# Ordering of the in-place z gate on the Scalar engine in the SSD layers: semaphore wait and final-step schedule

A Trainium2 kernel in raw Bass, reviewed for correctness before it was run.

## The reference

~~~python
import math
import jax, jax.numpy as jnp
from jax import lax
import numpy as np
D_MODEL = 1024
BATCH = 1
SEQ = 256
DEPTH = 4
GRID_W = 64
CTX_LEN = 256
N_MIXERS = 3
N_A = (DEPTH + 2) // 3
N_B = (DEPTH + 1) // 3
N_C = DEPTH // 3
SSM_EXPAND = 2
SSM_D_INNER = SSM_EXPAND * D_MODEL
SSM_HEAD_DIM = 64
SSM_HEADS = SSM_D_INNER // SSM_HEAD_DIM
SSM_STATE = 128
SSM_GROUPS = 8
SSM_CONV = 5
SSM_CHUNK = 128
SSM_BC_DIM = SSM_GROUPS * SSM_STATE
SSM_CONV_DIM = SSM_D_INNER + 2 * SSM_BC_DIM
SSM_IN_DIM = SSM_D_INNER + SSM_CONV_DIM + 2 * SSM_HEADS
ATTN_HEADS = 16
ATTN_KV_HEADS = 4
ATTN_HEAD_DIM = 64
ATTN_WIDTH = ATTN_HEADS * ATTN_HEAD_DIM
ATTN_KV_WIDTH = ATTN_KV_HEADS * ATTN_HEAD_DIM
ATTN_IN_DIM = ATTN_WIDTH + 2 * ATTN_KV_WIDTH + ATTN_WIDTH
ATTN_Q_BLOCK = 128
ROPE_THETA = 10000.0
POOL_WIDTH = 2 * D_MODEL
POOL_WINDOWS = (2, 4, 8, 16)
POOL_GROUPS = len(POOL_WINDOWS)
POOL_GROUP_DIM = POOL_WIDTH // POOL_GROUPS
DEEPNORM_ALPHA = (2 * DEPTH) ** 0.25
DEEPNORM_BETA = (8 * DEPTH) ** -0.25
LN_EPS = 1e-5
RMS_EPS = 1e-6
kernel_name = "hybrid_ssd_gqa_pool_flow_backbone"
F32 = jnp.float32
def _layer_norm(x, g, b):
    xf = x.astype(F32)
    mu = jnp.mean(xf, axis=-1, keepdims=True)
    var = jnp.mean(jnp.square(xf - mu), axis=-1, keepdims=True)
    return ((xf - mu) * lax.rsqrt(var + LN_EPS)).astype(x.dtype) * g + b
def _rms_norm(x, g):
    xf = x.astype(F32)
    return (xf * lax.rsqrt(jnp.mean(xf * xf, axis=-1, keepdims=True) + RMS_EPS)).astype(x.dtype) * g
def _dwconv_centred(u, w, b):
    pad = w.shape[0] // 2
    out = lax.conv_general_dilated(u, w[:, None, :], window_strides=(1,), padding=[(pad, pad)],
                                   dimension_numbers=('NWC', 'WIO', 'NWC'),
                                   feature_group_count=u.shape[-1])
    return out + b
def _axial_rope(n_tokens, dtype):
    rows = n_tokens // GRID_W
    row_ids = jnp.repeat(jnp.arange(rows), GRID_W).astype(F32)
    col_ids = jnp.tile(jnp.arange(GRID_W), rows).astype(F32)
    half = ATTN_HEAD_DIM // 2
    inv = ROPE_THETA ** (-jnp.arange(0, half, 2, dtype=F32) / half)
    ang = jnp.concatenate([row_ids[:, None] * inv, col_ids[:, None] * inv], axis=-1)
    return jnp.cos(ang).astype(dtype), jnp.sin(ang).astype(dtype)
def _apply_rope(x, cos, sin):
    x1, x2 = jnp.split(x, 2, axis=-1)
    c = cos[None, :, None, :]
    s = sin[None, :, None, :]
    return jnp.concatenate([x1 * c - x2 * s, x2 * c + x1 * s], axis=-1)
def _ssd_scan(xh, dt, a, bm, cm, h0):
    bsz, n_tok, n_heads, p_dim = xh.shape
    n_chunks = n_tok // SSM_CHUNK
    rep = n_heads // bm.shape[2]
    def to_chunks(t):
        return jnp.moveaxis(t.reshape((bsz, n_chunks, SSM_CHUNK) + t.shape[2:]), 1, 0)
    xs = (to_chunks(xh.astype(F32)), to_chunks(dt), to_chunks(bm.astype(F32)), to_chunks(cm.astype(F32)))
    lower = jnp.tril(jnp.ones((SSM_CHUNK, SSM_CHUNK), dtype=bool))
    def step(h, inp):
        xc, dtc, bc, cc = inp
        bc = jnp.repeat(bc, rep, axis=2)
        cc = jnp.repeat(cc, rep, axis=2)
        cum = jnp.cumsum(dtc * a, axis=1)
        seg = cum[:, :, None, :] - cum[:, None, :, :]
        decay = jnp.exp(jnp.where(lower[None, :, :, None], seg, -jnp.inf))
        xdt = xc * dtc[..., None]
        scores = jnp.einsum('blhn,bshn->blsh', cc, bc) * decay
        y = jnp.einsum('blsh,bshp->blhp', scores, xdt)
        y = y + jnp.einsum('blhn,bhpn->blhp', cc * jnp.exp(cum)[..., None], h)
        tail = jnp.exp(cum[:, -1:, :] - cum)
        h_new = h * jnp.exp(cum[:, -1, :])[:, :, None, None] + \
            jnp.einsum('bshn,bshp->bhpn', bc * tail[..., None], xdt)
        return h_new, y
    h_final, ys = lax.scan(step, h0, xs)
    y = jnp.moveaxis(ys, 0, 1).reshape(bsz, n_tok, n_heads, p_dim)
    return y, h_final
def _mamba_mixer(hx, hc, w_in, conv_w, conv_b, dt_bias, a_log, d_skip, norm_g, w_out, compute_ctx):
    def project(h):
        bsz, n_tok = h.shape[:2]
        zxbcdt = h @ w_in
        z, xbc, dt = jnp.split(zxbcdt, [SSM_D_INNER, SSM_D_INNER + SSM_CONV_DIM], axis=-1)
        xbc = jax.nn.silu(_dwconv_centred(xbc, conv_w, conv_b))
        xs, bm, cm = jnp.split(xbc, [SSM_D_INNER, SSM_D_INNER + SSM_BC_DIM], axis=-1)
        xs = xs.reshape(bsz, n_tok, SSM_HEADS, SSM_HEAD_DIM)
        bm = bm.reshape(bsz, n_tok, SSM_GROUPS, SSM_STATE)
        cm = cm.reshape(bsz, n_tok, SSM_GROUPS, SSM_STATE)
        dt = jax.nn.softplus(dt.reshape(bsz, n_tok, 2, SSM_HEADS).astype(F32) + dt_bias.astype(F32))
        return z, xs, bm, cm, dt
    a = -jnp.exp(a_log.astype(F32))
    zc, xc, bc, cc, dtc = project(hc)
    zx, xx, bx, cx, dtx = project(hx)
    h0 = jnp.zeros((hx.shape[0], SSM_HEADS, SSM_HEAD_DIM, SSM_STATE), F32)
    flip = lambda t: jnp.flip(t, axis=1)
    yc_f, sc_f = _ssd_scan(xc, dtc[:, :, 0], a[0], bc, cc, h0)
    yx_f, _ = _ssd_scan(xx, dtx[:, :, 0], a[0], bx, cx, sc_f)
    yc_b, sc_b = _ssd_scan(flip(xc), flip(dtc[:, :, 1]), a[1], flip(bc), flip(cc), h0)
    yx_b, _ = _ssd_scan(flip(xx), flip(dtx[:, :, 1]), a[1], flip(bx), flip(cx), sc_b)
    def finish(y_f, y_b_rev, xs, z):
        bsz, n_tok = xs.shape[:2]
        y = (y_f + flip(y_b_rev)).astype(xs.dtype) + xs * d_skip[:, None]
        y = y.reshape(bsz, n_tok, SSM_D_INNER)
        return _rms_norm(y * jax.nn.silu(z), norm_g) @ w_out
    out_x = finish(yx_f, yx_b, xx, zx)
    out_c = finish(yc_f, yc_b, xc, zc) if compute_ctx else None
    return out_x, out_c
def _attn_mixer(hx, hc, w_in, q_norm_g, k_norm_g, w_out, cos, sin, compute_ctx):
    n_rep = ATTN_HEADS // ATTN_KV_HEADS
    scale = ATTN_HEAD_DIM ** -0.5
    def project(h):
        bsz, n_tok = h.shape[:2]
        q, k, v, g = jnp.split(h @ w_in, [ATTN_WIDTH, ATTN_WIDTH + ATTN_KV_WIDTH,
                                          ATTN_WIDTH + 2 * ATTN_KV_WIDTH], axis=-1)
        q = _rms_norm(q.reshape(bsz, n_tok, ATTN_HEADS, ATTN_HEAD_DIM), q_norm_g)
        k = _rms_norm(k.reshape(bsz, n_tok, ATTN_KV_HEADS, ATTN_HEAD_DIM), k_norm_g)
        v = v.reshape(bsz, n_tok, ATTN_KV_HEADS, ATTN_HEAD_DIM)
        return q, k, v, g
    def attend(q, k, v):
        bsz, nq = q.shape[:2]
        qg = q.reshape(bsz, nq, ATTN_KV_HEADS, n_rep, ATTN_HEAD_DIM)
        s = jnp.einsum('bqkgd,bskd->bkgqs', qg, k).astype(F32) * scale
        p = jax.nn.softmax(s, axis=-1).astype(v.dtype)
        o = jnp.einsum('bkgqs,bskd->bqkgd', p, v)
        return o.reshape(bsz, nq, ATTN_WIDTH)
    qc, kc, vc, gc = project(hc)
    qx, kx, vx, gx = project(hx)
    qx = _apply_rope(qx, cos, sin)
    kx = _apply_rope(kx, cos, sin)
    k_all = jnp.concatenate([kc, kx], axis=1)
    v_all = jnp.concatenate([vc, vx], axis=1)
    bsz, n_tok = hx.shape[:2]
    n_blk = n_tok // ATTN_Q_BLOCK
    q_blocks = jnp.moveaxis(qx.reshape(bsz, n_blk, ATTN_Q_BLOCK, ATTN_HEADS, ATTN_HEAD_DIM), 1, 0)
    ox = lax.map(lambda qb: attend(qb, k_all, v_all), q_blocks)
    ox = jnp.moveaxis(ox, 0, 1).reshape(bsz, n_tok, ATTN_WIDTH)
    out_x = (ox * jax.nn.silu(gx)) @ w_out
    out_c = (attend(qc, kc, vc) * jax.nn.silu(gc)) @ w_out if compute_ctx else None
    return out_x, out_c
def _centred_mean_minus_self(u, window):
    bsz, n_tok, ch = u.shape
    lo_off = window // 2
    hi_off = window - 1 - lo_off
    cs = jnp.concatenate([jnp.zeros((bsz, 1, ch), F32), jnp.cumsum(u.astype(F32), axis=1)], axis=1)
    t = jnp.arange(n_tok)
    lo = jnp.clip(t - lo_off, 0, n_tok)
    hi = jnp.clip(t + hi_off + 1, 0, n_tok)
    win_sum = jnp.take(cs, hi, axis=1) - jnp.take(cs, lo, axis=1)
    cnt = (hi - lo).astype(F32)
    return (win_sum / cnt[None, :, None]).astype(u.dtype) - u
def _pool_mixer(hx, hc, w_in, group_w, layer_scale, w_out, compute_ctx):
    def branch(h):
        bsz, n_tok = h.shape[:2]
        u, z = jnp.split(h @ w_in, 2, axis=-1)
        parts = jnp.split(u, POOL_GROUPS, axis=-1)
        pooled = jnp.stack([_centred_mean_minus_self(p, w) for p, w in zip(parts, POOL_WINDOWS)],
                           axis=-2)
        mixed = jnp.einsum('btgi,gio->btgo', pooled, group_w).reshape(bsz, n_tok, POOL_WIDTH)
        return ((mixed * layer_scale) * jax.nn.silu(z)) @ w_out
    out_x = branch(hx)
    out_c = branch(hc) if compute_ctx else None
    return out_x, out_c
def setup_inputs(seed: int = 0) -> dict:
    key = jax.random.key(seed)
    ks = jax.random.split(key, 26)
    nrm = lambda k, shape, s: jax.random.normal(k, shape, F32) * s
    dt0 = jnp.exp(jax.random.uniform(ks[10], (N_A, 2, SSM_HEADS), F32, math.log(1e-3), math.log(1e-1)))
    return {
        "x": nrm(ks[0], (BATCH, SEQ, D_MODEL), 1.0),
        "c": nrm(ks[1], (BATCH, D_MODEL), 1.0),
        "ctx": nrm(ks[2], (BATCH, CTX_LEN, D_MODEL), 1.0),
        "c_ctx": nrm(ks[3], (D_MODEL,), 1.0),
        "mod_w": nrm(ks[4], (DEPTH, D_MODEL, 3 * D_MODEL), 0.5 * D_MODEL ** -0.5),
        "mod_b": nrm(ks[5], (DEPTH, 3 * D_MODEL), 0.02),
        "ln_g": 1.0 + nrm(ks[6], (DEPTH, D_MODEL), 0.02),
        "ln_b": nrm(ks[7], (DEPTH, D_MODEL), 0.02),
        "ssm_w_in": nrm(ks[8], (N_A, D_MODEL, SSM_IN_DIM), D_MODEL ** -0.5),
        "ssm_conv_w": nrm(ks[9], (N_A, SSM_CONV, SSM_CONV_DIM), SSM_CONV ** -0.5),
        "ssm_conv_b": nrm(ks[11], (N_A, SSM_CONV_DIM), 0.02),
        "ssm_dt_bias": dt0 + jnp.log(-jnp.expm1(-dt0)),
        "ssm_a_log": jnp.log(jax.random.uniform(ks[12], (N_A, 2, SSM_HEADS), F32, 1.0, 16.0)),
        "ssm_d": 1.0 + nrm(ks[13], (N_A, SSM_HEADS), 0.1),
        "ssm_norm_g": 1.0 + nrm(ks[14], (N_A, SSM_D_INNER), 0.02),
        "ssm_w_out": nrm(ks[15], (N_A, SSM_D_INNER, D_MODEL), DEEPNORM_BETA * SSM_D_INNER ** -0.5),
        "attn_w_in": nrm(ks[16], (N_B, D_MODEL, ATTN_IN_DIM), D_MODEL ** -0.5),
        "attn_q_norm": 1.0 + nrm(ks[17], (N_B, ATTN_HEAD_DIM), 0.02),
        "attn_k_norm": 1.0 + nrm(ks[18], (N_B, ATTN_HEAD_DIM), 0.02),
        "attn_w_out": nrm(ks[19], (N_B, ATTN_WIDTH, D_MODEL), DEEPNORM_BETA * ATTN_WIDTH ** -0.5),
        "pool_w_in": nrm(ks[20], (N_C, D_MODEL, 2 * POOL_WIDTH), D_MODEL ** -0.5),
        "pool_group_w": nrm(ks[21], (N_C, POOL_GROUPS, POOL_GROUP_DIM, POOL_GROUP_DIM), POOL_GROUP_DIM ** -0.5),
        "pool_scale": 1.0 + nrm(ks[22], (N_C, POOL_WIDTH), 0.05),
        "pool_w_out": nrm(ks[23], (N_C, POOL_WIDTH, D_MODEL), DEEPNORM_BETA * POOL_WIDTH ** -0.5),
    }
def reference(x, c, ctx, c_ctx, mod_w, mod_b, ln_g, ln_b,
              ssm_w_in, ssm_conv_w, ssm_conv_b, ssm_dt_bias, ssm_a_log, ssm_d, ssm_norm_g, ssm_w_out,
              attn_w_in, attn_q_norm, attn_k_norm, attn_w_out,
              pool_w_in, pool_group_w, pool_scale, pool_w_out):
    n_tok = x.shape[1]
    cos, sin = _axial_rope(n_tok, x.dtype)
    sc = jax.nn.silu(c)
    scc = jax.nn.silu(c_ctx)
    for i in range(DEPTH):
        kind = i % N_MIXERS
        j = i // N_MIXERS
        compute_ctx = i < DEPTH - 1
        shift_x, scale_x, gate_x = jnp.split((sc @ mod_w[i] + mod_b[i])[:, None, :], 3, axis=-1)
        shift_c, scale_c, gate_c = jnp.split(scc @ mod_w[i] + mod_b[i], 3, axis=-1)
        hx = x * (1.0 + scale_x) + shift_x
        hc = ctx * (1.0 + scale_c) + shift_c
        if kind == 0:
            out_x, out_c = _mamba_mixer(hx, hc, ssm_w_in[j], ssm_conv_w[j], ssm_conv_b[j], ssm_dt_bias[j],
                                        ssm_a_log[j], ssm_d[j], ssm_norm_g[j], ssm_w_out[j], compute_ctx)
        elif kind == 1:
            out_x, out_c = _attn_mixer(hx, hc, attn_w_in[j], attn_q_norm[j], attn_k_norm[j], attn_w_out[j],
                                       cos, sin, compute_ctx)
        else:
            out_x, out_c = _pool_mixer(hx, hc, pool_w_in[j], pool_group_w[j], pool_scale[j], pool_w_out[j],
                                       compute_ctx)
        x = _layer_norm(DEEPNORM_ALPHA * x + gate_x * out_x, ln_g[i], ln_b[i])
        if compute_ctx:
            ctx = _layer_norm(DEEPNORM_ALPHA * ctx + gate_c * out_c, ln_g[i], ln_b[i])
    return x
_drawn_inputs = setup_inputs
def setup_inputs(seed=0):
    import zlib
    import numpy as np
    out = dict(_drawn_inputs(seed))
    spreads = {}
    factors = {'ctx': 8.0,
     'c_ctx': 5.769,
     'mod_b': 6.225,
     'ssm_conv_b': 8.0,
     'ssm_d': 8.0,
     'ssm_norm_g': 8.0,
     'attn_w_in': 4.707,
     'attn_q_norm': 8.0,
     'attn_k_norm': 8.0,
     'attn_w_out': 4.848,
     'pool_scale': 8.0}
    for name, (base, spread) in spreads.items():
        noise = np.random.default_rng([zlib.crc32(name.encode()), seed]).standard_normal(out[name].shape)
        drawn = base * np.exp(spread * noise) if base else spread * noise
        out[name] = __import__('jax').numpy.asarray(drawn.astype(out[name].dtype))
    for name, factor in factors.items():
        out[name] = (out[name] * factor).astype(out[name].dtype)
    return out
~~~

## The kernel before

This version failed with a data race:

~~~text
RaceCondition: Single-core race (core 0)
WRITE(ys) without proper synchronization with prior op READ(ys) which is Activation instruction #376, but this WRITE is only synchronized with Activation instructions through #373.
Prior Instruction I-2088 : ACT Activation wait:S[g0_d0]>=14 out=[dt.float32@y_set:[[1024, 128], [1, 512]]] in=[dt.float32@ys_set+7168:[[8192, 128], [1, 512]], 0, dt.float32@dskc_set+14:[[16, 128], [1, 1]], 0] func=ActivationFunctionType.Copy  update:S[dx_a0]++1
Current Instruction I-2091 : ACT Activation wait:S[z_p0]>=22 out=[dt.float32@ys_set+7168:[[8192, 128], [1, 512]]] in=[dt.float32@ps_set+1024:[[4096, 128], [1, 512]], 0, 1, 0] func=ActivationFunctionType.Silu  update:S[z_a0]++1
~~~

Parts that the change does not touch are left out, as marked.

~~~python
import math
def backbone(nc, ins, out, depth=4):
    import concourse.bass as bass
    from concourse import mybir
    from contextlib import ExitStack
    F32, F32R = mybir.dt.float32, mybir.dt.float32r
    ACT, ALU = mybir.ActivationFunctionType, mybir.AluOpType
    ds = bass.ds
    D = ins["x"].shape[2]
    KT = D // 128
    NT = 4
    TOK = NT * 128
    SEG = TOK // 2
    DI = ins["ssm_norm_g"].shape[1]
    HEADS = ins["ssm_d"].shape[1]
    GRP = 8
    HG = HEADS // GRP
    PH = DI // HEADS
    GW = HG * PH
    BCW = GRP * 128
    DEEP = 4
    ALPHA = float((2 * DEEP) ** 0.25)
    LN_EPS, RMS_EPS = 1e-5, 1e-6
    UNIT = 1024
    RS, WS = 4, 4
    NH, NKV, HD = 16, 4, 64
    AW, KVW = NH * HD, NKV * HD
    PW = ins["pool_w_out"].shape[1]
    PGW = PW // 4
    WINDOWS = (2, 4, 8, 16)
    MOD_PARTS = 3
    MODS_AT = (0, 2, 4, 7, 12)
    ctx = ExitStack()
    def sb(name, shape, dt=F32, at=ctx):
        return at.enter_context(nc.sbuf_tensor(name, shape, dt))
    def sem(name):
        return ctx.enter_context(nc.semaphore(name))
# ... lines 38 to 72 left out
    BT = sb("BT", [128, NT, 128], at=mam)
# ... lines 74 to 81 left out
    SGW = 104
# ... lines 83 to 101 left out
    PADL, UW = 8, 8 + SEG + 8
# ... lines 103 to 114 left out
    ps = ctx.enter_context(nc.psum_tensor("ps", [128, 8, 512], F32))
    bank = [ps[:, b, :] for b in range(8)]
    pair = [ps[:, 2 * n:2 * n + 2, :].rearrange("p b n -> p (b n)") for n in range(4)]
    gate_dram = nc.dram_tensor("gate_scratch", (DEEP, 2 * KT, 128), F32, kind="Internal").ap()
    ec_dram = nc.dram_tensor("ec_scratch", (HEADS, 3, SEG), F32, kind="Internal").ap()
    cum_dram = nc.dram_tensor("cum_scratch", (GRP, 2, HG, TOK), F32, kind="Internal").ap()
# ... lines 121 to 143 left out
    EARLY = {1: [("k", 0, 0), ("k", 0, 1), ("v", 0, 0)],
# ... lines 145 to 149 left out
    W_PLACED = set()
# ... lines 151 to 165 left out
    MOD_SUMS = [[(0, 0, 8), (1, 0, 8), (2, 0, 4), (2, 4, 8)],
# ... lines 167 to 169 left out
    HEAD_SUMS, HEAD_UNITS = 2, 16
# ... lines 171 to 229 left out
    W_OF = {key: n for n, (key, _) in enumerate(w_units)}
    R_OF = {key: r for key, r in w_units}
    IS_EARLY = {(L, *key): u for L in EARLY for u, key in enumerate(EARLY[L])}
    IS_LATE = {(depth - 1, "out", chunks(depth - 1) - 2 + u, 0): u for u in range(2)}
    ring = [key for key, _ in w_units if key not in IS_EARLY and key not in IS_LATE]
    RING_OF = {key: n for n, key in enumerate(ring)}
    M_OF = {key: n for n, (key, _) in enumerate(m_units)}
    MR_OF = {key: r for key, r in m_units}
# ... lines 238 to 270 left out
    LOADS = []
    for r, (kind, n, key) in enumerate(items):
        LOADS.append((LOADS[r - RS] if r >= RS else 0) + 16 * len(load_item(key, 0)))
    SSD_PE = ("dt_p cum_p x_p bc_p z_p t1_p st_p scan_p ss_p out_p acc_p")
    SSD_ACT = ("dt_a turned_a tap_a silu_a exp_a cbdt_a sq_a yhi_a z_a dx_a")
    SSD_DVE = ("dt_d cbm_d tap_d seg_d w_d m_d h_d y_d g0_d ylo_d")
    SSD_POOL = ("xw_g wa_g sq_g")
    NORM_COUNTS = {"gate_p": 1, "gate_a": 1, "gate_stored": 16, "gate_loaded": 32, "ln_loaded": 32, "u_d": 5, "xhat_d": 1, "rms_d": 1, "rms_g": 1,
                   "ab_d": 4, "stat_g": 1, "turn_p": 2, "hf_a": 2, "hhi_a": 1, "hlo_d": 1, "resid_d": 2}
    PER_TILE = ("u_d", "xhat_d", "stat_g", "turn_p", "hf_a", "hhi_a", "hlo_d", "resid_d")
    HEAD_COUNTS = {"turn_p": 8, "hf_a": 4, "hhi_a": 4, "hlo_d": 4, "ab_d": 2}
# ... lines 282 to 469 left out
        return 6 * i - 2 + (k if i < GRP else k - 4)
    def proj_bank(i, k):
        return bank[proj_index(i, k) % 4]
    def proj_bank_free(eng, L, i, k):
        s = lay[L]
        n = proj_index(i, k) - 4
        if n < 0:
            if k == 3:
                eng.wait_ge(s["dt_a"], 1)
            return
        j, kind = (0, n) if n < 4 else divmod(n + 2, 6)
        if kind < 4:
            eng.wait_ge(s["tap_d"], 16 * j + 4 * kind + 4)
        else:
            eng.wait_ge(s["z_a"], 2 * (j - 1) + kind - 3)
    def c_of(g):
        return xcc[:, :] if g % 2 else xc[:, 3, :]
    GATE_STEP = 4
    def ssd_project(pe, L, i, k):
        s = lay[L]
        t0 = SEG if last_layer(L) and k >= 3 else 0
        what = ("x", "bc", "z")[k // 2]
        proj_bank_free(pe, L, i, k)
        if i == 0 and k < 2:
            t0 = SEG
        project(pe, proj_bank(i, k), (L, what, i if k < 4 else i - 1), k % 2, s[what + "_p"], t0)
    def pe_turn_inputs(pe, L, g):
        s = lay[L]
        for t in range(3):
            pe.wait_ge(s["silu_a"], 4 * g + t + 1)
            if g:
                pe.wait_ge(s["y_d"], y_done(L, g - 1, ("a3" if not last_layer(L) else "b1", "b1", "c3")[t]))
            if g and last_layer(L):
                pe.wait_ge(s["h_d"], 5 * g)
            src = ys[:, 2 * g + t, :] if t < 2 else xc[:, 2, :]
            for c in range(NT):
                last = pe.transpose(bank[4 + t][:, 128 * c:128 * c + 128], src[:, 128 * c:128 * c + 128],
                                    ident[:, :])
            last.then_inc(s["t1_p"], 1)
        pe.wait_ge(s["silu_a"], 4 * g + 4)
        for c in range(2 if last_layer(L) else 0, NT):
            k = slice(128 * c, 128 * c + 128)
            last = pe.matmul(bank[7][:, k], xc[:, 2, k], c_of(g)[:, k], start=True, stop=True)
        last.then_inc(s["t1_p"], 1)
    def pe_states(pe, L, g, k):
        s = lay[L]
        f, r = ((0, 1), (1, 0), (2, 3))[k]
        pe.wait_ge(s["turned_a"], 3 * g + 3)
        pe.wait_ge(s["xw_g"], 3 * g + k + 1)
        b = bank[(6, 4, 5)[k]]
        pe.matmul(b[:, 0:GW], BT[:, f, :], xw[:, k % 2, 0, :], start=True, stop=True)
        pe.matmul(b[:, GW:2 * GW], BT[:, r, :], xw[:, k % 2, 1, :], start=True, stop=True).then_inc(s["st_p"], 1)
    def pe_intra(pe, L, g, c0, b):
        s = lay[L]
        for c in (c0, c0 + 1):
            pe.wait_ge(s["m_d"], n_chunks(L) * g + c - first_chunk(L) + 1)
            for h in range(HG):
                t, e = divmod(h, 2)
                q = SEG * t + 128 * (c - c0)
                last = pe.matmul(bank[b][PH * e:PH * e + PH, q:q + 128], xT[:, c, PH * h:PH * h + PH],
                                 cum_b[:, c, 0, h, :], start=True, stop=True)
        last.then_inc(s["scan_p"], 1)
    def pe_inter(pe, L, g, b, *states):
        s = lay[L]
        for a, (c, k, d) in enumerate(states):
            for t in range(2):
                q = SEG * t + 128 * a
                last = pe.matmul(bank[b][:, q:q + 128], Hs[:, k, d, 128 * t:128 * t + 128],
                                 c_of(g)[:, 128 * c:128 * c + 128], start=True, stop=True)
        last.then_inc(s["scan_p"], 1)
    def first_chunk(L):
        return 2 if last_layer(L) else 0
    def n_chunks(L):
        return NT - first_chunk(L)
    def pe_scan_ctx(pe, L, g):
        s = lay[L]
        pe.wait_ge(s["cbm_d"], 2 * g + 2)
        if g + 1 == GATE_STEP:
            pe.wait_ge(s["gate_a"], s["base"]["gate_a"] + 1)
        pe_intra(pe, L, g, 0, 7)
        pe.wait_ge(s["h_d"], 5 * g + 3)
        pe_inter(pe, L, g, 4, (0, 0, 1), (1, 0, 0))
    def pe_scan_lat(pe, L, g, mods=None):
        s = lay[L]
        pe.wait_ge(s["h_d"], 5 * g + 5)
        pe_intra(pe, L, g, 2, 5)
        if mods:
            pe.wait_ge(mod_turned, mods_until(mods[0], mods[1] + 1))
        pe_inter(pe, L, g, 6, (2, 1, 0), (3, 2, 0))
        if last_layer(L):
            pe.wait_ge(s["cbm_d"], 2 * g + 2)
            if g + 1 == GATE_STEP:
                pe.wait_ge(s["gate_a"], s["base"]["gate_a"] + 1)
        else:
            pe.wait_ge(s["y_d"], y_done(L, g, "a1"))
        pe_inter(pe, L, g, 7, (2, 2, 1), (3, 1, 1))
    def ssd_pe_step(pe, L, i):
        s = lay[L]
        g = i - 1
        mods = step_sum(L, i)
        units = units_of(*mods) if mods else []
        has_ssd = 1 <= i <= GRP
        if i < GRP:
            ssd_project(pe, L, i, 0)
            if i == 0:
                pe_dt_turn(pe, L)
            if has_ssd:
                pe_turn_inputs(pe, L, g)
            ssd_project(pe, L, i, 1)
            ssd_project(pe, L, i, 2)
            if i == 0:
                ssd_pe_cum(pe, L)
            if has_ssd:
                pe_states(pe, L, g, 0)
                pe_states(pe, L, g, 1)
            if i == GATE_STEP:
                pe.wait_ge(s["cbm_d"], 2 * g + 2)
                pe_gate(pe, L)
            ssd_project(pe, L, i, 3)
            if has_ssd:
                pe_states(pe, L, g, 2)
            if i == 1:
                ssd_project(pe, L, i, 4)
            if i > 1:
                ssd_project(pe, L, i, 4)
            if mods:
                pe.wait_ge(s["h_d"], 5 * g + 1)
                pe_mod_units(pe, *mods, units, 6)
            if has_ssd and not last_layer(L):
                pe_scan_ctx(pe, L, g)
            if has_ssd:
                ssd_project(pe, L, i, 5)
                pe_scan_lat(pe, L, g, mods)
            return
        ssd_project(pe, L, GRP, 4)
        pe_turn_inputs(pe, L, g)
        ssd_project(pe, L, GRP, 5)
        pe_states(pe, L, g, 0)
        pe_states(pe, L, g, 1)
        pe_states(pe, L, g, 2)
        if last_layer(L):
            stage_pair(pe, L, 0)
            pe_scan_lat(pe, L, g)
            stage_pair(pe, L, 2)
            stage_pair(pe, L, 4)
            return
        if mods:
            pe.wait_ge(s["h_d"], 5 * g + 1)
            pe_mod_units(pe, *mods, units[:2], 6)
        pe_scan_ctx(pe, L, g)
        stage_a(pe, L, 0)
        if mods:
            pe_mod_units(pe, *mods, units[2:], 6)
        stage_a(pe, L, 1, (0, 1))
        pe_scan_lat(pe, L, g, mods)
        stage_a(pe, L, 1, (2, 3))
    def pe_sum_squares(pe, L):
        s = lay[L]
        pe.wait_ge(s["sq_g"], 2 * GRP + 1)
        pe.wait_ge(s["g0_d"], 2 * GRP)
        for tt in out_tiles(L):
            last = pe.matmul(bank[6][:, tt:tt + 1], sqs[:, 1, 128 * tt:128 * tt + 128], ones[:, 0:1],
                             start=True, stop=True)
        last.then_inc(s["ss_p"], 1)
    def ssd_act_step(act, L, i):
        s = lay[L]
        g = i - 1
        t0 = SEG if last_layer(L) else 0
        has_in, has_ssd = i < GRP, 1 <= i <= GRP
        first, nc = first_chunk(L), n_chunks(L)
        def first_tap(k):
            if k == 3:
                if i >= 2:
                    act.wait_ge(s["scan_p"], scan_done(L, i - 2, "it3"))
                dst, a = c_of(i), t0
            else:
                if g >= 0 and k == 2:
                    act.wait_ge(s["t1_p"], 4 * g + 4)
                dst, a = xc[:, k, :], 0
            what = "x" if k < 2 else "bc"
            act.wait_ge(s[what + "_p"], 3 * i + 1 + 2 * (k % 2))
            act.activation(dst[:, a:], proj_bank(i, k)[:, a:], ACT.Identity, scale=gp[:, i, 6 * k + 2:6 * k + 3],
                           bias=gp[:, i, 6 * k + 5:6 * k + 6]).then_inc(s["tap_a"], 1)
        def silu(k):
            act.wait_ge(s["tap_d"], 16 * i + 4 * k + 4)
            d = c_of(i)[:, t0:] if k == 3 else xc[:, k, :]
            if L == 0 and i == 0 and k == 0:
                act.wait_ge(mod_summed, HEAD_UNITS)
            act.activation(ys[:, 2 * i + k, :] if k < 2 else d, d, ACT.Silu).then_inc(s["silu_a"], 1)
        def dx():
            if g:
                act.wait_ge(s["g0_d"], 2 * g)
            else:
                act.wait_ge(s["dt_d"], DT_D.index("sg") + 1)
                act.wait_ge(s["cum_stored"], 32)
            for t in range(2):
                act.activation(y[:, t, t0:], ys[:, 2 * g + t, t0:], ACT.Copy,
                               scale=dskc[:, 2 * g + t:2 * g + t + 1]).then_inc(s["dx_a"], 1)
        def z_silu(n, t):
            act.wait_ge(s["z_p"], 3 * n + 1 + 2 * t)
            act.activation(ys[:, 2 * n + t, t0:], proj_bank(n + 1, 4 + t)[:, t0:], ACT.Silu).then_inc(s["z_a"], 1)
        def turned():
            for t in range(3):
                act.wait_ge(s["t1_p"], 4 * g + t + 1)
                if g and t < 2:
                    act.wait_ge(s["scan_p"], scan_done(L, g - 1, "in23"))
                    act.wait_ge(s["xw_g"], 3 * g)
                if g and t == 2:
                    act.wait_ge(s["st_p"], 3 * g)
                dst = xT[:, :, 128 * t:128 * t + 128] if t < 2 else BT[:, :, :]
                act.activation(dst, bank[4 + t].rearrange("p (c n) -> p c n", n=128),
                               ACT.Copy).then_inc(s["turned_a"], 1)
        def cb_dt(n):
            c = first + n
            act.wait_ge(s["cbm_d"], 2 * g + 2)
            if nc * g + n >= 2:
                act.wait_ge(s["m_d"], nc * g + n - 1)
            for h in range(HG):
                last = act.activation(Wb[:, n % 2, h, :], cb[:, 1, c, :], ACT.Copy,
                                      scale=sg[:, g, 48 + 4 * c + h:49 + 4 * c + h])
            last.then_inc(s["cbdt_a"], 1)
        def exps(ns):
            for n in ns:
                act.wait_ge(s["seg_d"], 2 * nc * g + 2 * n + 2)
                e = cum_b[:, first + n, 0, :, :]
                act.activation(e, e, ACT.Exp).then_inc(s["exp_a"], 1)
        def squares(o):
            for t in range(2):
                act.wait_ge(s["g0_d"], 2 * o + t + 1)
                if 2 * o + t:
                    act.wait_ge(s["sq_g"], 2 * o + t + 1)
                act.activation(sqs[:, 0, t0:], ys[:, 2 * o + t, t0:], ACT.Square).then_inc(s["sq_a"], 1)
        if not has_in and last_layer(L):
            dx()
            z_silu(g, 0)
            turned()
            z_silu(g, 1)
            for c in range(4):
                act_yhi(act, L, c)
            cb_dt(0)
            cb_dt(1)
            exps((0, 1))
            for c in (2, 3):
                act_split(act, L, "out", c, 0)
            for c in range(4, 12):
                act_yhi(act, L, c)
            for c in (4, 5):
                act_split(act, L, "out", c, 0)
            squares(g - 1)
            for c in (6, 7):
                act_split(act, L, "out", c, 0)
            squares(g)
            for c in (8, 9):
                act_split(act, L, "out", c, 0)
            return
        if not has_in:
            dx()
            z_silu(g, 0)
            turned()
            cb_dt(0)
            cb_dt(1)
            z_silu(g, 1)
            exps((0, 1))
            for c in range(4):
                act_yhi(act, L, c)
            for c in (2, 3):
                act_split(act, L, "out", c, 0)
            squares(g - 1)
            exps(range(2, nc))
            for n in range(2, nc):
                cb_dt(n)
            for c in range(4, 12):
                act_yhi(act, L, c)
            squares(g)
            return
        if i:
            act_split2(act, L, "bc", i)
        else:
            act.wait_ge(s["dt_d"], DT_D.index("gp") + 1)
        if has_ssd:
            turned()
        first_tap(0)
        if last_layer(L):
            first_tap(1)
        if has_ssd:
            cb_dt(0)
            cb_dt(1)
        if not last_layer(L):
            first_tap(1)
        if i == 0:
            first_tap(2)
            ssd_act_cum(act, L)
            silu(0)
            silu(1)
            first_tap(3)
            silu(2)
            silu(3)
            return
        silu(0)
        if has_ssd:
            act_split2(act, L, "z", g)
        silu(1)
        first_tap(2)
        dx()
        if i >= 2:
            squares(i - 2)
        if i == GATE_STEP:
            act_gate(act, L)
        if has_ssd:
            exps(range(nc))
        first_tap(3)
        next_x = ("x", i + 1) if i + 1 < GRP else ("z", i)
        if last_layer(L):
            act_split2(act, L, *next_x)
        silu(2)
        if has_ssd:
            z_silu(g, 0)
            for n in range(2, nc):
                cb_dt(n)
        silu(3)
        if not last_layer(L):
            act_split2(act, L, *next_x)
        z_silu(g, 1)
        if i + 1 == GRP:
            for c in (0, 1):
                act_split(act, L, "out", c, 0)
    def ssd_dve_step(dve, L, i, T):
        s = lay[L]
        g = i - 1
        t0 = SEG if last_layer(L) else 0
        has_in, has_ssd = i < GRP, 1 <= i <= GRP
        mods = step_sum(L, i)
        first, nc = first_chunk(L), n_chunks(L)
        def by_head(ap, shape):
            return ap.unsqueeze(len(shape) - 1).broadcast_to(shape)
        def tap(k, n):
            o = c_of(i) if k == 3 else xc[:, k, :]
            a = 1 if k == 3 and last_layer(L) else 0
            at = (0, 1, 3, 4)[n]
            d = at - 2
            lo, hi = max(0, -d), SEG - max(0, d)
            ov = o.rearrange("p (s t) -> p s t", t=SEG)[:, a:, lo:hi]
            iv = proj_bank(i, k).rearrange("p (s t) -> p s t", t=SEG)[:, a:, lo + d:hi + d]
            if n:
                T["tap_d"].wait(dve)
            else:
                dve.wait_ge(s["tap_a"], 4 * i + k + 1)
            T["tap_d"].inc(dve.scalar_tensor_tensor(ov, iv, gp[:, i, 6 * k + at:6 * k + at + 1], ov,
                                                    ALU.mult, ALU.add))
        def taps(k):
            for n in range(4):
                tap(k, n)
        def decay(n):
            offset(n)
            least(n)
        def offset(n):
            c = first + n
            dve.wait_ge(s["cum_loaded"][c], 16 * (GRP * (L // 3) + g) + 16)
            e = cum_b[:, c, :, :, :].rearrange("p d h n -> p (d h) n")
            T["seg_d"].inc(dve.tensor_tensor(e, e, by_head(sg[:, g, 8 * c:8 * c + 8], (128, 8, 128)), ALU.subtract))
        def least(n):
            c = first + n
            T["seg_d"].wait(dve)
            T["seg_d"].inc(dve.tensor_tensor(cum_b[:, c, 0, :, :], cum_b[:, c, 0, :, :], cum_b[:, c, 1, :, :], ALU.min))
        def mask(d):
            dve.wait_ge(s["t1_p"], 4 * g + 4)
            if g:
                dve.wait_ge(*((s["cbdt_a"], nc * g) if d else (s["wa_g"], nc * g)))
            dve.tensor_tensor(cb[:, d, first:, :],
                              bank[7][:, 128 * first:].rearrange("p (c n) -> p c n", n=128),
                              (upto, since)[d][:, :].unsqueeze(1).broadcast_to((128, nc, 128)),
                              ALU.mult).then_inc(s["cbm_d"], 1)
        def masks():
            mask(0)
            mask(1)
        def weigh_steps(n):
            dve.wait_ge(s["cbdt_a"], nc * g + n + 1)
            dve.wait_ge(s["wa_g"], nc * g + n + 1)
            T["w_d"].inc(dve.tensor_tensor(Wb[:, n % 2, :, :], Wb[:, n % 2, :, :], Wa[:, n % 2, :, :], ALU.add))
        def mix(n):
            c = first + n
            dve.wait_ge(s["w_d"], nc * g + n + 1)
            dve.wait_ge(s["exp_a"], nc * g + n + 1)
            T["m_d"].inc(dve.tensor_tensor(cum_b[:, c, 0, :, :], cum_b[:, c, 0, :, :], Wb[:, n % 2, :, :], ALU.mult))
        def state(k):
            if k == 0:
                dve.wait_ge(s["st_p"], 3 * g + 1)
                if g:
                    dve.wait_ge(s["scan_p"], scan_done(L, g - 1, "it3"))
                T["h_d"].inc(dve.tensor_copy(Hs[:, 0, :, :], bank[6].rearrange("p (d n) -> p d n", d=2)))
                return
            state_decayed(k)
            state_added(k)
        def state_decayed(k):
            e = sg[:, g, 88 + 8 * (k - 1):96 + 8 * (k - 1)]
            T["h_d"].wait(dve)
            T["h_d"].inc(dve.tensor_tensor(
                Hs[:, k, :, :].rearrange("p d (h q) -> p (d h) q", q=PH),
                Hs[:, k - 1, :, :].rearrange("p d (h q) -> p (d h) q", q=PH),
                by_head(e, (128, 8, PH)), ALU.mult))
        def state_added(k):
            dve.wait_ge(s["st_p"], 3 * g + k + 1)
            p = bank[(6, 4, 5)[k]].rearrange("p (d n) -> p d n", d=2)
            T["h_d"].wait(dve)
            T["h_d"].inc(dve.tensor_tensor(Hs[:, k, :, :], Hs[:, k, :, :], p, ALU.add))
        def y_op(n, name, out_, a, b, op):
            job = {"a1": "in01", "a2": "it01", "a3": "it01", "b1": "in23", "m": "it3", "c2": "it3", "c3": "it3"}[name]
            dve.wait_ge(s["scan_p"], scan_done(L, n, job))
            if name not in ("a1", "b1", "a2", "m"):
                T["y_d"].wait(dve)
            T["y_d"].inc(dve.tensor_tensor(out_, a, b, op))
        tiles = lambda p: p.rearrange("p (t n) -> p t n", t=2)
        y_first, y_second = y[:, :, 0:SEG], y[:, :, SEG:TOK]
        def y_ctx_intra(n):
            dve.wait_ge(s["dx_a"], 2 * n + 2)
            y_op(n, "a1", y_first, y_first, tiles(bank[7]), ALU.add)
        def y_ctx_scaled(n):
            dve.wait_ge(ec_loaded, 32 * (GRP * (L // 3) + n) + 32)
            y_op(n, "a2", tiles(bank[4]), tiles(bank[4]), ec[:, :, 0, :], ALU.mult)
        def y_ctx_inter(n):
            y_op(n, "a3", y_first, y_first, tiles(bank[4]), ALU.add)
        def y_ctx(n):
            y_ctx_intra(n)
            y_ctx_scaled(n)
            y_ctx_inter(n)
        def y_lat_intra(n):
            dve.wait_ge(s["dx_a"], 2 * n + 2)
            y_op(n, "b1", y_second, y_second, tiles(bank[5]), ALU.add)
        def y_lat_scaled(n):
            dve.wait_ge(ec_loaded, 32 * (GRP * (L // 3) + n) + 32)
            sums = pair[3].rearrange("p (a t n) -> p a t n", a=2, t=2)
            y_op(n, "m", sums, sums, ec[:, :, 1:3, :].rearrange("p t a n -> p a t n"), ALU.mult)
        def y_lat_inter(n, d):
            y_op(n, ("c2", "c3")[d], y_second, y_second, tiles(bank[6 + d]), ALU.add)
        def y_lat(n):
            y_lat_intra(n)
            y_lat_scaled(n)
            for d in range(2):
                y_lat_inter(n, d)
        def gate(o, t):
            if t == 0:
                dve.wait_ge(s["y_d"], y_done(L, o, "c3"))
            dve.wait_ge(s["z_a"], 2 * o + t + 1)
            dve.tensor_tensor(ys[:, 2 * o + t, t0:], y[:, t, t0:], ys[:, 2 * o + t, t0:],
                              ALU.mult).then_inc(s["g0_d"], 1)
        if not has_in and last_layer(L):
            y_lat(i - 2)
            gate(i - 2, 0)
            gate(i - 2, 1)
            decay(0)
            decay(1)
            masks()
            for c in (0, 1):
                dve_ylo(dve, L, c)
            for c in (0, 1):
                dve_split(dve, L, "out", c, 0)
            weigh_steps(0)
            weigh_steps(1)
            state(0)
            state(1)
            mix(0)
            mix(1)
# ... lines 932 to 1168 left out
    DT_D = ["gp", "v", "nabs", "w", "r", "zero", "num", "den", "inv", "numu", "pos", "log1p", "dt", "dtA",
# ... lines 1170 to 1431 left out
    GATE_BANK = (7, 5, 7)
# ... lines 1433 to 1550 left out
    NEG_HALF = small[:, 0:1]
    FOURTH = {1: ("v", 0, 1), 2: ("u", (0, 1), 1)}
# ... lines 1553 to 1653 left out
    SCALE = HD ** -0.5
    NPAIR = 6
# ... lines 1656 to 1681 left out
    SPLIT_AT = {(0, 2): ("q", 3, 0), (0, 3): ("q", 3, 1), (1, 0): ("g", 2, 0), (1, 1): ("g", 2, 1),
                (1, 2): ("g", 3, 0), (1, 3): ("g", 3, 1), (1, 5): ("out", 0, 0), (2, 0): ("out", 1, 0),
                (2, 4): ("out", 2, 0), (2, 5): ("out", 3, 0)}
    GATE_SLOTS = ((5, 7, 9, 11), (5, 7, 9, 11), (1, 3, 5, 7))
    TURN_SLOTS = ((0, 8, 10), (0, 8, 10), (0, 7, 9))
# ... lines 1687 to 1699 left out
    def attn_pe(pe, L):
# ... lines 1701 to 1819 left out
        N = NPAIR * NKV
# ... lines 1821 to 1832 left out
    def attn_act(act, L):
# ... lines 1834 to 1848 left out
        def gate_tanh(g, t):
            act.wait_ge(s["g_p"], 3 * g + 1 + 2 * t)
            act.activation(ys[:, 2 * g + t, :], bank[(4 if g == 0 else 6) + t], ACT.Tanh,
                           scale=0.5).then_inc(s["th_a"], 1)
        def turned(g, r):
            act.wait_ge(s["turn_p_"], 3 * g + r + 1)
            if g >= 2:
# ... lines 1856 to 1888 left out
        act_split2(act, L, "q", 2)
        turned(0, 0)
        read_half(2, 0)
        turned(0, 1)
        turned(0, 2)
        read_half(2, 1)
        act_split2(act, L, "g", 1)
        for g in range(NKV):
            for m in range(NPAIR):
# ... lines 1898 to 1905 left out
                for r in range(3):
                    if g < 3 and m == TURN_SLOTS[g][r] // 2:
                        turned(g + 1, r)
                for t in range(2):
                    if g < 3 and m == GATE_SLOTS[g][2 * t + 1] // 2 + 1:
# ... lines 1911 to 1925 left out
    NORM_OPS = 4 + 2 * 4
    def norm_end(n):
        return NORM_OPS * (n + 1)
    def attn_dve(dve, L):
        s = lay[L]
        more = L + 1 < depth
        T = Tally(s["norm_d"])
        R = Tally(s["rc_d"])
        M = Tally(s["mx_d"])
# ... lines 1935 to 2076 left out
    POOL_SUM_BANK = (6, 6, 7, 6, 7, 6)
# ... lines 2078 to 2171 left out
    def pool_dve(dve, L):
        s = lay[L]
        more = L + 1 < depth
        T = Tally(s["pool_d"])
# ... lines 2176 to 2344 left out
    def _(dve):
# ... lines 2346 to 2354 left out
        for L in range(depth):
            if L % 3 == 0:
                ssd_dve_start(dve, L)
                s = lay[L]
                T = {k: Tally(s[k]) for k in ("tap_d", "seg_d", "w_d", "m_d", "h_d", "y_d")}
# ... lines 2360 to 2413 left out
_INS = ["x", "c", "ctx", "c_ctx", "mod_w", "mod_b", "ln_g", "ln_b", "ssm_w_in", "ssm_conv_w", "ssm_conv_b",
        "ssm_dt_bias", "ssm_a_log", "ssm_d", "ssm_norm_g", "ssm_w_out", "attn_w_in", "attn_q_norm",
        "attn_k_norm", "attn_w_out", "pool_w_in", "pool_group_w", "pool_scale", "pool_w_out"]
def kernel(**inputs):
# ... lines 2418 to 2423 left out
    for name in _INS:
        a = np.ascontiguousarray(inputs[name])
        arrays[f"in_{name}"] = a
        aps[name] = nc.dram_tensor(f"in_{name}", a.shape, mybir.dt.from_np(a.dtype), kind="ExternalInput").ap()
# ... lines 2428 to 2434 left out
    for name, a in (("rope", rope), ("inv_count", (1.0 / count).astype(np.float32))):
        arrays[f"in_{name}"] = a
        aps[name] = nc.dram_tensor(f"in_{name}", a.shape, mybir.dt.float32, kind="ExternalInput").ap()
    out = nc.dram_tensor("out_x", inputs["x"].shape, mybir.dt.float32, kind="ExternalOutput").ap()
# ... lines 2439 to 2442 left out
~~~

## The change

The SSD step keeps silu(x) in `ys`, uses it for the transposes and the D-skip product, then overwrites the same slice with silu(z). The change makes each `z_silu` wait until the skip product `dx` has finished reading its slice. In the drain step of both layer kinds it also moves `turned()` ahead of the first `z_silu`, so the PE transposes of that slice are known to be complete before it is overwritten.

~~~diff
--- before.py
+++ after.py
@@ -666,8 +666,9 @@
                 act.activation(y[:, t, t0:], ys[:, 2 * g + t, t0:], ACT.Copy,
                                scale=dskc[:, 2 * g + t:2 * g + t + 1]).then_inc(s["dx_a"], 1)
         def z_silu(n, t):
             act.wait_ge(s["z_p"], 3 * n + 1 + 2 * t)
+            act.wait_ge(s["dx_a"], 2 * n + t + 1)
             act.activation(ys[:, 2 * n + t, t0:], proj_bank(n + 1, 4 + t)[:, t0:], ACT.Silu).then_inc(s["z_a"], 1)
         def turned():
             for t in range(3):
                 act.wait_ge(s["t1_p"], 4 * g + t + 1)
@@ -700,10 +701,10 @@
                     act.wait_ge(s["sq_g"], 2 * o + t + 1)
                 act.activation(sqs[:, 0, t0:], ys[:, 2 * o + t, t0:], ACT.Square).then_inc(s["sq_a"], 1)
         if not has_in and last_layer(L):
             dx()
+            turned()
             z_silu(g, 0)
-            turned()
             z_silu(g, 1)
             for c in range(4):
                 act_yhi(act, L, c)
             cb_dt(0)
@@ -723,12 +724,12 @@
                 act_split(act, L, "out", c, 0)
             return
         if not has_in:
             dx()
-            z_silu(g, 0)
             turned()
             cb_dt(0)
             cb_dt(1)
+            z_silu(g, 0)
             z_silu(g, 1)
             exps((0, 1))
             for c in range(4):
                 act_yhi(act, L, c)
~~~

## The check

The check is the build for the chip, then a run in the instruction-level simulator with its race detector on. The run must end, and the outputs must be finite and agree with the reference within bounds. The ways it can end:

A. it passes
B. a data race: two accesses to the same memory (SBUF, PSUM or DRAM) that nothing orders, a PSUM bank conflict among them
C. a semaphore race: a wait that different increments can meet, or an increment or clear that is not ordered with a wait and can change what the wait sees
D. deadlock or hang: instructions wait on each other for ever, whether the build finds the cycle, the simulator stops, or the run times out
E. NaN or inf turns up in an output or on the way
F. wrong values: finite, but they differ from the reference by more than the check allows
G. a read of memory that was never written or still holds another tile's data, or an access out of bounds
H. the build refuses the kernel: no space, an operand or instruction that the hardware rules do not allow, or a check of the builder such as low-precision accumulation
I. the chip stops the program with an error

## The review, before the run

**`ys[:, 2n+t, :]`, the reported race.** The x `silu(k)` writes the slice. PE transposes read it in `pe_turn_inputs`, `dx()` reads it on ACT, `z_silu` overwrites it, and DVE's `gate` reads and rewrites it.
- *dx read against z_silu write.* The new line is `act.wait_ge(s["dx_a"], 2 * n + t + 1)`. `dx()` runs once per step i = 1..8 and increments twice, so `dx_a` is 2g+1 after t=0 and 2g+2 after t=1. For g=7 the waits are 15 and 16, exactly the two copies concerned. ACT is the only engine seen to increment `dx_a`, and the DVE waits `2 * n + 2` agree.
- *Can the new wait block?* In every branch `dx()` precedes `z_silu(g, ...)` in ACT program order, and step 0 returns before either. It cannot block.
- *PE transposes against z_silu write.* In step 8, PE projects z half 0 (k=4) before `pe_turn_inputs`. `z_p >= 22` therefore says nothing about the transposes of `ys[14]`. The old order let silu(z) land before that transpose, a second fault behind the reported one. `turned()` now comes first in both drain branches and waits `t1_p` 29, 30 and 31, which cover both x slices and the B slice. In steps 1 to 7, `turned()` already ran early.
- *gate.* It waits `z_a` 2o+t+1 and, at t=0, `y_d`. Unchanged.

**`y`.** `dx` for g waits `g0_d >= 2*g`, so both gates of g-1 have read it. The y operations wait `dx_a >= 2n+2`. `g0_d >= 14` also carries `z_a >= 14`, which orders step 7's silu writes before step 8's `dx` reads.

**Deadlock from the new order.**
- `turned()` at g=7 needs `t1_p` up to 31, `scan_done(L, 6, "in23")`, `xw_g` 21 and `st_p` 21. PE issues the transposes after project (8,4) and before (8,5).
- Project (8,4) has index 46, bank 2, and waits `tap_d >= 124`. Project (8,5) has index 47, bank 3, and waits 128. Neither needs group 7's `z_a`.
- In the non-last branch `z_silu(g, 0)` now sits behind `cb_dt(0)` and `cb_dt(1)`. These need `cbm_d >= 16` and `m_d` 27 and 28. The masks need `t1_p` 32 plus the previous step's `wa_g` and `cbdt_a`; the mixes belong to g=6.
- Only `gate(7, ...)` and later bank reuse need `z_a` 15. The scan that `gate(7, ...)` follows needs the masks first. No cycle was found.

**PSUM banks.** Banks 2 and 3 hold z until silu reads them. Moving `z_silu(g, 0)` behind `turned()` means `turned_a` no longer implies that bank 2 is free, so a consumer relying on that would now race. The Trainium skill's "PSUM — Partial Sum Buffer" says two engines in one bank and quadrant collide without arbitration.
- Non-last layers: `stage_a(pe, L, 0)` follows `pe_scan_ctx`, which waits `m_d`. `mix` waits `exp_a`, and the exps follow both z silus on ACT.
- Last layer: `stage_pair(pe, L, 0)` comes before the scan. It should need chunks 0 and 1 from `act_yhi`, which ACT issues after both z silus. Bank 3 was already read after `turned()` in the old order, so it needed such protection anyway.

**Other counts.** `turned_a`, `cbdt_a` and `z_a` keep their totals, and the two z silus keep their relative order. `xT`, `BT` and `Wb` reuse is guarded as before (`xw_g`, `st_p`, `m_d`). No shape, index, dtype or allocation changes, and there is no new uninitialised read.

**Numerics.** The slice passes through silu(x), silu(z), then y·silu(z), as the reference requires once the order holds. The skip product uses silu(x) with the per-head column `dskc[:, 2g+t]`.

**Least trusted.** The last SSD layer's drain step and the output stages after the old stopping point (`stage_pair`, `act_yhi`, `squares`), part of which is not shown. The earlier run stopped in group 7 of the first layer, so a latent unordered access could still sit beyond it. The visible waits there close.

Chances: A 0.69, B 0.15, C 0.02, D 0.05, E 0.01, F 0.05, G 0.01, H 0.01, I 0.01.

Forecast: A

## The result

The version passed the check.

## Why

**Skip product against gate, both on ACT.** The earlier run decides what had to be fixed. Its message names a Copy reading `ys_set+7168` with the scale at `dskc_set+14`, then a Silu writing `ys_set+7168`. With 512 columns per slice, 7168 is slice 14, so g = 7 and t = 0. The Copy's wait of 14 equals `2*g`, and the Silu's wait of 22 equals `3*n+1`. Both are in the drain step, where `dx()` stood directly before `z_silu(g, 0)`. The detector did not accept ACT's program order as proof that the read was over: the write was "only synchronized with Activation instructions through #373".

The new line `act.wait_ge(s["dx_a"], 2 * n + t + 1)` supplies that proof. `dx()` increments `dx_a` twice per group, so group 7 brings it to 15 and 16, and the two gates wait for exactly those values. `dx()` precedes both gates in every shown branch, so the wait cannot hang ACT. One less, `2*n + t`, would be met at t = 0 by group 6's 14 and leave the reported pair unordered. One more would ask for 3 at t = 1 of group 0, when ACT has issued only two increments and the next `dx()` comes later on ACT itself, so ACT would hang there. Neither was run.

**PE transposes against gate.** In step 8, PE runs `ssd_project(pe, L, GRP, 4)` and then `pe_turn_inputs(pe, L, g)`. So `z_p` can be 22 before `ys` slice 14 has been transposed, and the new wait says nothing of PE. With `turned()` first, ACT waits for `t1_p` 29, 30 and 31, and the first two cover the x slices. Adding the wait while leaving the old order would have left this overwrite unordered: a race, or silu(z) in `xT`. Not run.

The reorder alone would not suffice by the lines shown. None of the waits in `turned()` or `cb_dt` visibly depends on group 7's `dx_a`. Not run.

**No cycle.** `turned()` needs PE's transposes, which follow project (8,4). That projection has index 46 and waits for `tap_d` 124. Project (8,5) has index 47 and waits for 128. Neither needs group 7's gate. In the SSD layer that is not last, where they now precede the gate, `cb_dt(0)` and `cb_dt(1)` need `cbm_d` 16 and `m_d` 27 and 28; those mixes belong to group 6. The passing run confirms that the wider schedule ends.

**PSUM bank 2.** Index 46 lies in bank 2, which matches `ps_set+1024` in the message, and the gate now reads it later than before. In the SSD layer that is not last, the scan's `pe.wait_ge(s["m_d"], ...)` follows the exps, which ACT issues after both gates. In the last layer the order rests on output-stage code left out above; there the pass is the evidence.

**What is not settled.** The earlier run stopped at its first race, so it does not show whether the PE overlap would also have been reported. Groups 0 to 6 of the first layer passed the old code without the new wait. For t = 0, which wait ordered them is not pinned down by the shown lines, so the new line may be redundant there.

## On a chip

The pass shows the order and values for the simulated run; no chip run is shown. The Trainium skill's "ScalarE: Activation LUTs" gives measured table errors, up to 165 ULP for exp; with no chip run shown, agreement with the reference on a chip stays open. Whether the old ACT overwrite would have gone wrong on silicon is supported by nothing shown.

## The review in hindsight

The forecast was right. The step that decided it was listing every reader of the overwritten slice, not only the one in the error message. From PE's order the review concluded that "`z_p >= 22` therefore says nothing about the transposes of `ys[14]`", which explains why the edit needs a reorder as well as a wait. The counts 15 and 16 for `dx_a` then closed the reported pair.

Two limits are real but small. It did not ask what had ordered `dx()` and `z_silu` in groups 0 to 6 of the old code, which had passed without the new wait. For bank 2 in the last layer it wrote that `stage_pair` "should need chunks 0 and 1 from `act_yhi`". That was an inference about lines left out above, and the review marked the same area as least trusted.

## What to carry to other kernels

When a buffer is overwritten in place, list every reader on every engine and find a wait for each; the race report here named one pair. Program order on one engine was not accepted as completion here, so for a later write on the same engine look for a wait that implies the reader has finished, directly or through another engine. Check a new wait on an engine's own semaphore with numbers at the first and last trips: one too low can be met by an earlier increment, one too high may wait for an increment that comes later on the same engine or not at all. When a PSUM read moves later in a schedule, recheck who reuses its bank.
